# A change to a kernel

A Trainium2 kernel in Tile for eight cores. Each change is traced through the code before it is run; then its result is given, and at the end why.

## The inputs

From the reference program:

~~~python
D_MODEL = 1024
BATCH = 1
SEQ = 2048
DEPTH = 1
D_MIX = D_MODEL
A_HEADS = 4
A_HEAD_DIM = 128
A_WIDTH = A_HEADS * A_HEAD_DIM
SGU_CHUNK = 128
B_HEADS = 4
B_HEAD_V = 128
B_HEAD_K = 64
B_WIDTH_V = B_HEADS * B_HEAD_V
B_WIDTH_K = B_HEADS * B_HEAD_K
GATE_RANK = 16
GATE_TAU = 16.0
GLA_CHUNK = 64
OFF_U = 0
OFF_V = OFF_U + A_WIDTH
OFF_Q = OFF_V + A_WIDTH
OFF_K = OFF_Q + B_WIDTH_K
OFF_BV = OFF_K + B_WIDTH_K
OFF_G = OFF_BV + B_WIDTH_V
OFF_LR = OFF_G + B_WIDTH_V
D_IN = OFF_LR + GATE_RANK
D_FF = 2816
CONV_K = 3
EPS = 1e-6
kernel_name = "hybrid_sgu_gla_convffn_block"
_first_inputs = setup_float32
_narrow_inputs = setup_float32
~~~

The reference program's inputs, by name, type and shape, before any split over the cores:

~~~text
x: bfloat16 [1, 2048, 1024]
norm_mix_pre: bfloat16 [1, 1024]
w_in: bfloat16 [1, 1024, 2576]
sgu_ln_g: bfloat16 [1, 512]
sgu_ln_b: bfloat16 [1, 512]
sgu_w_s: bfloat16 [1, 4, 128, 128]
sgu_b: bfloat16 [1, 4, 128]
gla_w_gk: bfloat16 [1, 16, 256]
gla_b_gk: bfloat16 [1, 256]
gla_norm_g: bfloat16 [1, 128]
w_out: bfloat16 [1, 1024, 1024]
norm_mix_post: bfloat16 [1, 1024]
norm_ffn_pre: bfloat16 [1, 1024]
w_up: bfloat16 [1, 1024, 5632]
conv_w: bfloat16 [1, 3, 5632]
conv_b: bfloat16 [1, 5632]
w_down: bfloat16 [1, 2816, 1024]
norm_ffn_post: bfloat16 [1, 1024]
~~~

## The kernel

This version passes the check below.

~~~python
import numpy as np
import concourse.bass as bass
import concourse.tile as tile
from concourse import mybir
from concourse.libnrt import (
    TRN2_NUM_CORES_PER_NODE,
    PhysicalAddress,
    get_dma_mask_from_physical,
    logical_to_physical_core_id,
)
BF = mybir.dt.bfloat16
F32 = mybir.dt.float32
I32 = mybir.dt.int32
ALU = mybir.AluOpType
AF = mybir.ActivationFunctionType
AX = mybir.AxisListType
ET = mybir.EngineType
NT = 2
P = 128
D = 1024
KO = 8
DFF = 2816
FT = 22
EPS = 1e-6
NW = 11
BIG = 1e18
NF = 3
CS = ((0, 512), (512, 896), (896, 1024))
def input_shard_spec():
    return {"x": (None, ("core_a", "core_b", "hbm"), None)}
def kernel(tc, ins, outs):
    nc = tc.nc
    PE, V, S, G, SY = nc.tensor, nc.vector, nc.scalar, nc.gpsimd, nc.sync
    groups = [list(range(8))]
    ins = {k: v[tuple([slice(None)] * len(v.shape))] for k, v in ins.items()}
    x_in = ins["x"][0]
    w_in = ins["w_in"][0].rearrange("(ko p) c -> p ko c", p=P)
    w_out = ins["w_out"][0].rearrange("(ko p) c -> p ko c", p=P)
    w_up = ins["w_up"][0].rearrange("(ko p) c -> p ko c", p=P)
    w_dn = ins["w_down"][0].rearrange("(kt p) c -> p kt c", p=P)
    out = outs[0][0]
    prev = np.zeros((8, P, 24), np.float32)
    for r in range(8):
        prev[r, :, :r] = 1.0
        prev[r, :, 8 + r:16] = 1.0
        if r > 0:
            prev[r, :, 15 + r] = 1.0
    prev_d = nc.inline_tensor(prev, name="prevt")
    from contextlib import ExitStack
    with ExitStack() as es:
        cpool = es.enter_context(tc.sbuf_pool(name="const", bufs=1))
        wpool = es.enter_context(tc.sbuf_pool(name="w", bufs=NW))
        kpool = es.enter_context(tc.sbuf_pool(name="keep", bufs=1))
        pspool = es.enter_context(tc.psum_pool(name="ps", bufs=8))
        def ps(dt=F32, shape=(P, 512), nm="ps"):
            return pspool.tile(list(shape), dt, tag="ps", name=nm)
        es.enter_context(tc.manual_schedule(engines=None))
        x = kpool.tile([P, NT, D], BF, name="x")
        r0 = [cpool.tile([8, P], BF, name=f"r0{i}") for i in range(2)]
        wgk = cpool.tile([17, 256], BF, name="wgk")
        lrw = cpool.tile([P, KO, 16], BF, name="lrw")
        SY.dma_start(out=x[:, 0, :], in_=x_in[0:P, :])
        S.dma_start(out=r0[0][:], in_=ins["norm_mix_pre"][0].rearrange("(a b) -> a b", b=P))
        SY.dma_start(out=x[:, 1, :], in_=x_in[P:2 * P, :])
        S.dma_start(out=r0[1][:], in_=ins["norm_ffn_pre"][0].rearrange("(a b) -> a b", b=P))
        SY.dma_start(out=lrw[:], in_=w_in[:, :, 2560:2576])
        chunks = []
        for c0 in (1024, 1536, 512, 0, 2048):
            chunks.append(("in", c0))
        chunks.append(("out", 0))
        chunks.append(("out", 4))
        for i in range(11):
            chunks.append(("up", i))
        for i in range(6):
            chunks.append(("dn", i))
        wt = {}
        def load(i, after=None):
            kind, a = chunks[i]
            tl = wpool.tile([P, 4096], BF, tag="w", name=f"w{i}")
            dm = []
            if kind == "in":
                v = tl[:].rearrange("p (k c) -> p k c", k=8)
                n = 256 if i == 0 else 512
                for c, k0, k1 in (((256, 0, 4), (256, 4, 8), (0, 0, 8)) if i == 0 else ((0, 0, 8),)):
                    dm.append(SY.dma_start(out=v[:, k0:k1, c:c + n], in_=w_in[:, k0:k1, a + c:a + c + n]))
            elif kind == "out":
                v = tl[:].rearrange("p (k c) -> p k c", k=4)
                dm.append(SY.dma_start(out=v, in_=w_out[:, a:a + 4, :]))
            elif kind == "up":
                v = tl[:].rearrange("p (k h c) -> p k h c", k=8, h=2)
                for h in range(2):
                    dm.append(SY.dma_start(out=v[:, :, h, :],
                                           in_=w_up[:, :, h * DFF + a * 256:h * DFF + (a + 1) * 256]))
            else:
                n = min(4, FT - 4 * a)
                v = tl[:].rearrange("p (k c) -> p k c", k=4)
                dm.append(SY.dma_start(out=v[:, 0:n, :], in_=w_dn[:, 4 * a:4 * a + n, :]))
            wt[i] = v
            if after is not None:
                tc.add_manual_dep(dm[0].ins, after.ins.name,
                                  mybir.DependencyInfo(mybir.DependencyClass.Sync, mybir.DependencyReason.DATA),
                                  reason="the exchange goes ahead of this load")
        load(0)
        SY.dma_start(out=wgk[0:16, :], in_=ins["gla_w_gk"][0])
        SY.dma_start(out=wgk[16:17, :], in_=ins["gla_b_gk"])
        load(1)
        ws = cpool.tile([P, 4, P], BF, name="ws")
        SY.dma_start(out=ws[:], in_=ins["sgu_w_s"][0].rearrange("h t s -> t h s"))
        lng = cpool.tile([P, 512], BF, name="lng")
        SY.dma_start(out=lng[:], in_=ins["sgu_ln_g"].partition_broadcast(P))
        lnb = cpool.tile([P, 512], BF, name="lnb")
        SY.dma_start(out=lnb[:], in_=ins["sgu_ln_b"].partition_broadcast(P))
        load(2)
        pid = SY.partition_id()
        prev_s = cpool.tile([P, 24], F32, name="prev_s")
        SY.dma_start(out=prev_s[:], in_=prev_d[bass.ds(pid, 1), :, :].rearrange("o p f -> (o p) f"))
        gng = cpool.tile([1, P], BF, name="gng")
        SY.dma_start(out=gng[:], in_=ins["gla_norm_g"])
        load(3)
        bs = cpool.tile([P, 512], BF, name="bs")
        SY.dma_start(out=bs[:], in_=ins["sgu_b"].rearrange("o h t -> o (h t)").partition_broadcast(P))
        cw = ins["conv_w"][0].rearrange("i (f c) -> i f c", c=P)
        r1 = cpool.tile([88, P], BF, name="r1")
        SY.dma_start(out=r1[:], in_=ins["conv_w"][0, 0:2, :].rearrange("i (f c) -> (i f) c", c=P))
        r2 = cpool.tile([88, P], BF, name="r2")
        SY.dma_start(out=r2[0:44, :], in_=cw[2])
        SY.dma_start(out=r2[44:88, :], in_=ins["conv_b"][0].rearrange("(f c) -> f c", c=P))
        load(4)
        epsc = cpool.tile([P, 1], F32, name="epsc")
        V.memset(epsc[:], EPS)
        ones_f = cpool.tile([P, P], BF, name="ones_f")
        V.memset(ones_f[:], 1.0)
        onesr = cpool.tile([P, P], F32, name="onesr")
        V.memset(onesr[:], 1.0)
        sp0 = cpool.tile([P, 1], F32, name="sp0")
        S.activation(sp0[:], epsc[:], AF.Softplus)
        ident = cpool.tile([P, P], BF, name="ident")
        G.affine_select(out=ident[:], in_=ones_f[:], pattern=[[-1, P]], compare_op=ALU.is_equal,
                        fill=0.0, base=0, channel_multiplier=1)
        nhalf = cpool.tile([P, 4], F32, name="nhalf")
        G.memset(nhalf[:], -0.5)
        lrT = cpool.tile([17, NT * P], BF, name="lrT")
        G.memset(lrT[:], 1.0)
        tri = cpool.tile([P, P], BF, name="tri")
        G.affine_select(out=tri[:], in_=ones_f[:], pattern=[[1, P]], compare_op=ALU.is_ge,
                        fill=0.0, base=0, channel_multiplier=-1)
        ea = es.enter_context(ExitStack())
        apool = ea.enter_context(tc.sbuf_pool(name="act", bufs=1))
        spool = ea.enter_context(tc.sbuf_pool(name="small", bufs=2))
        attnT = [apool.tile([P, 4, P], BF, name=f"attnT{t}") for t in range(NT)]
        uab = apool.tile([P, 2, 256], BF, name="uab")
        sinb = apool.tile([P, 2, 256], BF, name="sinb")
        rec = kpool.tile([P, 8, 130], I32, name="rec")
        recb = rec[:].bitcast(BF)
        hal = kpool.tile([P, 8, KO], I32, name="hal")
        ccx = es.enter_context(ExitStack())
        cc = ccx.enter_context(tc.collective(replica_groups=groups, shared_outs=[rec[:], hal[:]], sems=2))
        rsem, hsem = cc.sems
        def keep_warm(n, dst):
            for _ in range(n):
                PE.matmul(dst[:, 0:P], ones_f[:], ones_f[:], start=True, stop=True)
        gcol = cpool.tile([P, 16], F32, name="gcol")
        gpre = gcol[:, 0:8]
        gffn = gcol[:, 8:16]
        hT = apool.tile([P, KO, NT * P], BF, name="hT")
        junk_s = apool.tile([P, D], BF, name="junk_s")
        junk_v = apool.tile([P, D], BF, name="junk_v")
        xtp = {}
        XS = (5, 6)
        def x_transpose(t):
            for g, (lo, hi) in enumerate(((0, XS[t]), (XS[t], 8))):
                tp = ps(BF, (P, 1024), f"xT{t}{g}")
                xtp[t, g] = tp[:].rearrange("p (k c) -> p k c", k=8)
                for k in range(lo, hi):
                    PE.transpose(xtp[t, g][:, k, :], x[:, t, k * P:(k + 1) * P], ident[:])
        msx = kpool.tile([P, 3], F32, name="msx")
        msxe = kpool.tile([P, NT], F32, name="msxe")
        plr = ps(nm="plr")
        keep_warm(18, plr)
        pt = ps(BF, (P, 1024), "r0T")
        PE.transpose(pt[:, 0:8], r0[0][:], ident[0:8, 0:8])
        V.tensor_copy(gcol[:, 0:8], pt[:, 0:8])
        S.activation(junk_s[:], x[:, 0, :], AF.Square, scale=1.0 / 32, accum_out=msx[:, 0:1])
        x_transpose(0)
        x_transpose(1)
        PE.transpose(pt[:, 8:16], r0[1][:], ident[0:8, 0:8])
        keep_warm(1, plr)
        rs = kpool.tile([P, NT], F32, name="rs")
        for t in range(NT):
            n = XS[t]
            V.tensor_tensor(hT[:, 0:n, t * P:(t + 1) * P], xtp[t, 0][:, 0:n, :],
                            gpre[:, 0:n].unsqueeze(2).to_broadcast([P, n, P]), ALU.mult)
            if t == 0:
                V.tensor_scalar(msxe[:, 0:1], msx[:, 0:1], EPS, None, ALU.add)
                G.tensor_tensor(rs[:, 0:1], msxe[:, 0:1], nhalf[:, 0:1], ALU.pow)
            for k in range(n, 8):
                S.activation(hT[:, k, t * P:(t + 1) * P], xtp[t, 1][:, k, :], AF.Copy, scale=gcol[:, k:k + 1])
        V.scalar_tensor_tensor(junk_v[:, 0:512], x[:, 1, 0:512], 1.0 / D, x[:, 1, 0:512], ALU.mult, ALU.mult,
                               accum_out=msx[:, 1:2])
        S.activation(junk_s[:, 0:512], x[:, 1, 512:], AF.Square, scale=1.0 / 32, accum_out=msx[:, 2:3])
        V.scalar_tensor_tensor(msxe[:, 1:2], msx[:, 1:2], EPS, msx[:, 2:3], ALU.add, ALU.add)
        G.tensor_tensor(rs[:, 1:2], msxe[:, 1:2], nhalf[:, 0:1], ALU.pow)
        rhi = kpool.tile([P, NT], BF, name="rhi")
        rlo = kpool.tile([P, NT], F32, name="rlo")
        dg = spool.tile([P, 2, NT, P], BF, name="dg", bufs=1)
        for t in range(NT):
            S.activation(dg[:, 0, t, :], ident[:], AF.Copy, scale=rs[:, t:t + 1])
        for t in range(NT):
            G.memset(attnT[t][:], 0.0)
        G.memset(uab[:], 0.0)
        G.memset(sinb[:], 0.0)
        wqk = wt[0]
        pk = ps(nm="pk")
        pq = ps(nm="pq")
        lrs = spool.tile([P, NT, 16], BF, name="lrs", bufs=1)
        for t in range(NT):
            for k in range(KO):
                PE.matmul(plr[:, t * 16:(t + 1) * 16], hT[:, k, t * P:(t + 1) * P], lrw[:, k, :],
                          start=k == 0, stop=k == KO - 1)
            for k4 in (0, 4):
                for m in range(2):
                    for k in range(k4, k4 + 4):
                        PE.matmul(pk[:, m * 256 + t * P:m * 256 + (t + 1) * P],
                                  wqk[:, k, 256 + m * P:256 + (m + 1) * P], hT[:, k, t * P:(t + 1) * P],
                                  start=(t, m, k) == (0, 0, 0), stop=(t, m, k) == (1, 1, KO - 1))
        V.tensor_tensor(lrs[:], plr[:, 0:32].rearrange("p (t c) -> p t c", t=NT),
                        rs[:].unsqueeze(2).to_broadcast([P, NT, 16]), ALU.mult)
        V.tensor_copy(rhi[:], rs[:])
        V.tensor_tensor(rlo[:], rs[:], rhi[:], ALU.subtract)
        for t in range(NT):
            S.activation(dg[:, 1, t, :], ident[:], AF.Copy, scale=rlo[:, t:t + 1])
        def q_mm(m, lo, hi):
            for k in range(lo, hi):
                PE.matmul(pq[:, m * 256:(m + 1) * 256], wqk[:, k, m * P:(m + 1) * P], hT[:, k, :],
                          start=k == 0, stop=k == KO - 1)
        q_mm(0, 0, 4)
        for t in range(NT):
            PE.transpose(pt[0:16, 16 + t * P:16 + (t + 1) * P], lrs[:, t, :], ident[:])
        V.tensor_copy(lrT[0:16, :], pt[0:16, 16:16 + NT * P])
        msx4 = kpool.tile([P, NT], F32, name="msx4")
        V.tensor_scalar(msx4[:], msxe[:], 4.0, None, ALU.mult)
        V.tensor_copy(gcol[:, 8:16], pt[:, 8:16])
        rsh = kpool.tile([P, NT], F32, name="rsh")
        V.tensor_scalar(rsh[:], rs[:], 0.5, None, ALU.mult)
        prs = ps(nm="prs")
        q_mm(0, 4, 8)
        for i in range(2):
            PE.matmul(prs[:, 0:256], ones_f[:], dg[:, i].rearrange("p t i -> p (t i)"), start=i == 0, stop=i == 1)
        rsb = apool.tile([P, 256], F32, name="rsb")
        S.activation(rsb[:], prs[:, 0:256], AF.Copy)
        rsb2 = rsb[:].unsqueeze(1).to_broadcast([P, 2, 256])
        pg = ps(nm="pg")
        for t in range(NT):
            PE.matmul(pg[:, t * 256:(t + 1) * 256], lrT[:, t * P:(t + 1) * P], wgk[:], start=True, stop=True)
        gk = apool.tile([P, NT, 256], BF, name="gk")
        S.activation(gk[:].rearrange("p t f -> p (t f)"), pg[:], AF.Softplus, scale=-1.0)
        S.activation(sp0[:], gk[:, 0, 0:1], AF.Exp, scale=-1.0)
        q_mm(1, 0, 8)
        kT = apool.tile([P, 4, P], BF, name="kT")
        V.tensor_tensor(kT[:].rearrange("p (m t) i -> p m (t i)", m=2), pk[:].rearrange("p (m n) -> p m n", m=2),
                        rsb2, ALU.mult)
        pb = ps(nm="pb")
        for m in range(2):
            for t in range(NT):
                PE.matmul(pb[:, (m * 2 + t) * P:(m * 2 + t + 1) * P], gk[:, t, m * P:(m + 1) * P], tri[:],
                          start=True, stop=True)
        bT = apool.tile([P, 4, P], F32, name="bT")
        V.tensor_copy(bT[:].rearrange("p a i -> p (a i)"), pb[:])
        nb = apool.tile([P, 6], F32, name="nb")
        V.tensor_scalar(nb[:, 0:4], bT[:, :, P - 1], -1.0 / 16, None, ALU.mult)
        nbv = nb[:, 0:4].rearrange("p (m t) -> p m t", t=2)
        V.tensor_tensor(nb[:, 4:6], nbv[:, :, 0], nbv[:, :, 1], ALU.add)
        ed = apool.tile([P, 4, P], BF, name="ed")
        for a in (0, 2, 1, 3):
            S.activation(ed[:, a, :], bT[:, a, :], AF.Exp, scale=1.0 / 16, bias=nb[:, a:a + 1])
        pd = apool.tile([P, 4], F32, name="pd")
        S.activation(pd[:], nb[:, 0:4], AF.Exp)
        pay = apool.tile([P, 130], I32, name="pay")
        S.activation(pay[:, 128:130].bitcast(F32), nb[:, 4:6], AF.Exp)
        qT = apool.tile([P, 4, P], BF, name="qT")
        V.scalar_tensor_tensor(qT[:].rearrange("p (m t) i -> p m (t i)", m=2),
                               pq[:].rearrange("p (m n) -> p m n", m=2), 0.125, rsb2, ALU.mult, ALU.mult)
        kdT = apool.tile([P, 4, P], BF, name="kdT")
        V.tensor_tensor(kdT[:], kT[:], ed[:], ALU.mult)
        cen = bT[:].rearrange("p a (b i) -> p a b i", i=32)
        dks = []
        for b in range(4):
            n = 32 * (b + 1)
            dk = spool.tile([P, 4, n], F32, tag=f"dk{b}", name=f"dk{b}", bufs=1)
            G.tensor_tensor(dk[:], bT[:, :, 0:n], cen[:, :, b, 15:16].to_broadcast([P, 4, n]), ALU.subtract)
            dks.append(dk)
        vb = apool.tile([P, NT, 512], BF, name="vb")
        pkd = ps(BF, (P, 1024), "pkd")
        kd = apool.tile([P, 4, P], BF, name="kd")
        pvs = {}
        def vb_mm(t, lo, hi):
            if lo == 0:
                pvs[t] = ps(nm=f"pv{t}")
            for k in range(lo, hi):
                PE.matmul(pvs[t][:], hT[:, k, t * P:(t + 1) * P], wt[1][:, k, :], start=k == 0, stop=k == KO - 1)
            if hi == KO:
                S.activation(vb[:, t, :], pvs[t][:], AF.Copy, scale=rs[:, t:t + 1])
        vb_mm(0, 0, 8)
        vb_mm(1, 0, 4)
        for a in range(4):
            PE.transpose(pkd[:, a * P:(a + 1) * P], kdT[:, a, :], ident[:])
        vb_mm(1, 4, 8)
        V.tensor_copy(kd[:].rearrange("p a f -> p (a f)"), pkd[:, 0:512])
        pU, pW = ps(nm="pU"), ps(nm="pW")
        upd = apool.tile([P, 512], F32, name="upd")
        def state_mm(dst, t):
            for m in range(2):
                PE.matmul(dst[:, m * 256:(m + 1) * 256], kd[:, 2 * m + t, :], vb[:, t, m * 256:(m + 1) * 256],
                          start=True, stop=True)
        state_mm(pU, 0)
        dq = apool.tile([P, 4, P], F32, name="dq")
        for a in range(4):
            V.tensor_tensor(dq[:, a, :].rearrange("p (b i) -> p b i", i=32), cen[:, a],
                            cen[:, a, :, 15:16].to_broadcast([P, 4, 32]), ALU.subtract)
        for m in range(2):
            V.tensor_scalar(upd[:, m * 256:(m + 1) * 256], pU[:, m * 256:(m + 1) * 256], pd[:, 2 * m + 1:2 * m + 2], None,
                            ALU.mult)
        eb = apool.tile([P, 4, P], BF, name="eb")
        S.activation(eb[:], bT[:], AF.Exp, scale=-1.0 / 16)
        S.activation(dks[0][:], dks[0][:], AF.Exp, scale=1.0 / 16)
        S.activation(dks[1][:], dks[1][:], AF.Exp, scale=1.0 / 16)
        S.activation(dq[:], dq[:], AF.Exp, scale=-1.0 / 16)
        S.activation(dks[2][:], dks[2][:], AF.Exp, scale=1.0 / 16)
        va = apool.tile([P, NT, 512], BF, name="va")
        pva = [None, None]
        def va_mm(t, lo, hi):
            if lo == 0:
                pva[t] = ps(nm=f"pva{t}")
            for k in range(lo, hi):
                PE.matmul(pva[t][:], hT[:, k, t * P:(t + 1) * P], wt[2][:, k, :], start=k == 0, stop=k == KO - 1)
        qi = apool.tile([P, 4, P], BF, name="qi")
        V.tensor_tensor(qi[:], qT[:], eb[:], ALU.mult)
        qg = apool.tile([P, 2, P], BF, name="qg")
        for m in range(2):
            G.tensor_scalar(qg[:, m, :], qi[:, 2 * m + 1, :], pd[:, 2 * m:2 * m + 1], None, ALU.mult)
        qc = apool.tile([P, 4, P], BF, name="qc")
        kc = [apool.tile([P, 4, 32 * (b + 1)], BF, name=f"kc{b}") for b in range(4)]
        def kc_op(b):
            V.scalar_tensor_tensor(kc[b][:], dks[b][:], BIG, kT[:, :, 0:32 * (b + 1)], ALU.min, ALU.mult)
        va_mm(1, 0, 4)
        state_mm(pW, 1)
        va_mm(1, 4, 8)
        payL = pay[:].bitcast(BF)[:, 0:256].rearrange("p (m v) -> p m v", m=2)
        def head_of(t_, s):
            return t_[s * 64:(s + 1) * 64, :].rearrange("p (m s v) -> p m s v", m=2, s=2)[:, :, s, :]
        for s in range(2):
            V.tensor_tensor(payL[s * 64:(s + 1) * 64], head_of(pW, s), head_of(upd, s), ALU.add)
        V.scalar_tensor_tensor(qc[:], dq[:], BIG, qT[:], ALU.min, ALU.mult)
        cc.remote_dma_broadcast_einops(rec[:], pay[:], remote_sem=rsem, repeat="R p f -> S p R f")
        sent1 = cc.last_trigger
        cc.wait_inc(rsem, 16, acquire=[rec[:]])
        load(5, after=sent1)
        load(6)
        load(7)
        gpost = cpool.tile([P, D], BF, name="gpost")
        SY.dma_start(out=gpost[:], in_=ins["norm_mix_post"].partition_broadcast(P))
        gfpost = cpool.tile([P, D], BF, name="gfpost")
        SY.dma_start(out=gfpost[:], in_=ins["norm_ffn_post"].partition_broadcast(P))
        gfc = cpool.tile([P, 8], BF, name="gfc")
        SY.dma_start(out=gfc[:], in_=ins["norm_ffn_post"][0].rearrange("(a p) -> p a", p=P))
        for i in range(8, NW):
            load(i)
        S.activation(dks[3][:], dks[3][:], AF.Exp, scale=1.0 / 16)
        for s in range(2):
            S.activation(uab[s * 64:(s + 1) * 64, :, s * P:(s + 1) * P], head_of(pU, s), AF.Copy)
        S.activation(sp0[:], dks[3][:, 0, 0:1], AF.Gelu)
        for b in range(4):
            kc_op(b)
        cwT = cpool.tile([P, 2, 88], F32, name="cwT")
        gngc = cpool.tile([P, 1], F32, name="gngc")
        def conv_params():
            pc = ps(BF, (P, 1024), "pc")
            for i, r in enumerate((r1, r2)):
                PE.transpose(pc[:, i * 88:(i + 1) * 88], r[:], ident[0:88, 0:88])
            return pc
        pws = ps(BF, (P, 1024), "pws")
        wsT = cpool.tile([P, 4, P], BF, name="wsT")
        for h in range(4):
            PE.transpose(pws[:, h * P:(h + 1) * P], ws[:, h, :], ident[:])
        PE.transpose(pws[:, 512:513], gng[:], ident[0:1, 0:1])
        V.tensor_copy(gngc[:], pws[:, 512:513])
        V.tensor_tensor(wsT[:], pws[:, 0:512].rearrange("p (h t) -> p h t", h=4),
                        tri[:].unsqueeze(1).to_broadcast([P, 4, P]), ALU.mult)
        vgs, vst = {}, {}
        def va_gelu(t):
            vgs[t] = spool.tile([P, 512], F32, tag="vg", name=f"vg{t}", bufs=2)
            vs = vst[t] = spool.tile([P, 5], F32, tag="vs", name=f"vs{t}")
            S.activation(vgs[t][:], pva[t][:], AF.Gelu, scale=rs[:, t:t + 1], accum_out=vs[:, 0:1])
            V.tensor_scalar(vs[:, 4:5], vs[:, 0:1], -512 ** -1.5, None, ALU.mult)
            V.tensor_scalar(vs[:, 1:2], vs[:, 0:1], -1.0 / 512, None, ALU.mult)
            S.activation(junk_s[:, 512 * t:512 * t + 512], vgs[t][:], AF.Square, bias=vs[:, 4:5], scale=512 ** -0.5, accum_out=vs[:, 2:3])
        def va_norm(t):
            vs = vst[t]
            V.tensor_scalar(vs[:, 2:3], vs[:, 2:3], EPS, None, ALU.add)
            G.tensor_tensor(vs[:, 3:4], vs[:, 2:3], nhalf[:, 0:1], ALU.pow)
        vos = {}
        vns = {}
        def va_center(t):
            vs = vst[t]
            vns[t] = spool.tile([P, 512], BF, tag="vn", name=f"vn{t}", bufs=2)
            V.tensor_scalar(vns[t][:], vgs[t][:], vs[:, 1:2], vs[:, 3:4], ALU.add, ALU.mult)
        def va_gain(t):
            vo = vos[t] = spool.tile([P, 512], BF, tag="vo", name=f"vo{t}", bufs=2)
            V.tensor_tensor(vo[:], vns[t][:], lng[:], ALU.mult)
        def va_add(t):
            V.tensor_tensor(va[:, t, :], vos[t][:], lnb[:], ALU.add)
        uT = apool.tile([P, NT, 4, P], BF, name="uT")
        pus, us = {}, {}
        def u_mm(t):
            pus[t] = ps(nm=f"puT{t}")
            for m in range(4):
                for k in range(KO):
                    PE.matmul(pus[t][:, m * P:(m + 1) * P], wt[3][:, k, m * P:(m + 1) * P],
                              hT[:, k, t * P:(t + 1) * P], start=k == 0, stop=k == KO - 1)
        def us_op(t):
            us[t] = spool.tile([P, 4, P], F32, tag="us", name=f"us{t}", bufs=2)
            V.tensor_tensor(us[t][:], pus[t][:].rearrange("p (m i) -> p m i", m=4),
                            rsb[:, t * P:(t + 1) * P].unsqueeze(1).to_broadcast([P, 4, P]), ALU.mult)
        def u_act(t):
            S.activation(uT[:, t, :, :], us[t][:], AF.Gelu)
        pavs = {}
        def attn_mm(t):
            pavs[t] = [ps(nm=f"pa{t}{s}")[:, 0:256].rearrange("p (m i) -> p m i", m=2) for s in range(2)]
            for b in range(4):
                n = 32 * (b + 1)
                for m in range(2):
                    for s in range(2):
                        pr = slice(s * 64, (s + 1) * 64)
                        PE.matmul(pavs[t][s][0:n, m, 32 * b:32 * b + 32], kc[b][pr, 2 * m + t, :],
                                  qc[pr, 2 * m + t, 32 * b:32 * b + 32], start=True, stop=True)
        def attn_mask(t, pieces=range(8)):
            av = attnT[t][:].rearrange("p (m s) i -> p m s i", s=2)
            for b, s in ((i // 2, i % 2) for i in pieces):
                    n = 32 * (b + 1)
                    V.tensor_tensor(av[0:n, :, s, 32 * b:32 * b + 32], pavs[t][s][0:n, :, 32 * b:32 * b + 32],
                                    tri[0:n, 32 * b:32 * b + 32].unsqueeze(1).to_broadcast([n, 2, 32]), ALU.mult)
        sg = apool.tile([P, NT, 512], BF, name="sg")
        pgos, ths = {}, {}
        def g_mm(t, lo, hi):
            if lo == 0:
                pgos[t] = ps(nm=f"pgo{t}")
            for k in range(lo, hi):
                PE.matmul(pgos[t][:], hT[:, k, t * P:(t + 1) * P], wt[4][:, k, :], start=k == 0, stop=k == KO - 1)
        def g_tanh(t):
            ths[t] = spool.tile([P, 512], F32, tag="th", name=f"th{t}", bufs=2)
            S.activation(ths[t][:], pgos[t][:], AF.Tanh, scale=rsh[:, t:t + 1])
        def g_gate(t):
            V.scalar_tensor_tensor(sg[:, t, :], ths[t][:], 1.0, pgos[t][:], ALU.add, ALU.mult)
        oT = apool.tile([P, KO, NT * P], BF, name="oT")
        pzs, pos, orr, zbs = {}, {}, {}, {}
        def z_mm(t):
            pz = pzs[t] = ps(nm=f"pz{t}")
            for h in range(4):
                PE.matmul(pz[:, h * P:(h + 1) * P], va[:, t, h * P:(h + 1) * P], wsT[:, h, :], start=h == 0, stop=h == 3)
        def z_add(t):
            zbs[t] = spool.tile([P, 4, P], BF, tag="zb", name=f"zb{t}", bufs=2)
            V.tensor_tensor(zbs[t][:].rearrange("p h i -> p (h i)"), pzs[t][:], bs[:], ALU.add)
        def z_out(t):
            V.tensor_tensor(oT[:, 0:4, t * P:(t + 1) * P], zbs[t][:], uT[:, t, :, :], ALU.mult)
        def po_attn(t):
            po = pos[t] = ps(nm=f"po{t}")
            for h in range(4):
                PE.matmul(po[:, h * P:(h + 1) * P], attnT[t][:, h, :], vb[:, t, h * P:(h + 1) * P],
                          start=h == 0, stop=False)
        def po_u(m):
            PE.matmul(pos[1][:, m * 256:(m + 1) * 256], qi[:, 2 * m + 1, :], uab[:, m, :], start=False, stop=False)
        def po_s(t, m):
            PE.matmul(pos[t][:, m * 256:(m + 1) * 256], qg[:, m, :] if t else qi[:, 2 * m, :], sinb[:, m, :],
                      start=False, stop=m == 1)
        osss = {}
        def po_norm(t):
            oss = osss[t] = spool.tile([P, 4], F32, tag="oss", name=f"oss{t}")
            for h in range(4):
                osq = spool.tile([P, P], BF, tag="osq", name=f"osq{t}{h}")
                S.activation(osq[:], pos[t][:, h * P:(h + 1) * P], AF.Square, scale=128 ** -0.5, accum_out=oss[:, h:h + 1])
        def po_rstd(t):
            oa = spool.tile([P, 4], F32, tag="oa", name=f"oa{t}")
            orr[t] = spool.tile([P, 4], F32, tag="orr", name=f"orr{t}")
            V.tensor_scalar(oa[:], osss[t][:], EPS, msx4[:, t:t + 1], ALU.add, ALU.mult)
            G.tensor_tensor(orr[t][:], oa[:], nhalf[:], ALU.pow)
        ogs, odg = {}, {}
        def gla_og(t):
            ogs[t] = spool.tile([P, 512], BF, tag="og", name=f"og{t}", bufs=2)
            V.tensor_tensor(ogs[t][:], pos[t][:], sg[:, t, :], ALU.mult)
        def gla_diag(t, e, hs):
            if t not in odg:
                odg[t] = spool.tile([P, 4, P], BF, tag="odg", name=f"odg{t}", bufs=2)
            for h in hs:
                if e is not S:
                    e.tensor_scalar(odg[t][:, h, :], ident[:], orr[t][:, h:h + 1], None, ALU.mult)
                else:
                    S.activation(odg[t][:, h, :], ident[:], AF.Copy, scale=orr[t][:, h:h + 1])
        pots = {}
        def gla_tail(t):
            pot = pots[t] = ps(nm=f"pot{t}")
            for h in range(4):
                PE.matmul(pot[:, h * P:(h + 1) * P], ogs[t][:, h * P:(h + 1) * P], odg[t][:, h, :], start=True, stop=True)
        def gla_out(t):
            pot = pots[t]
            for q in range(2):
                S.activation(oT[:, 4 + 2 * q:6 + 2 * q, t * P:(t + 1) * P],
                             pot[:, q * 256:(q + 1) * 256].rearrange("p (h i) -> p h i", h=2), AF.Copy, scale=gngc[:])
        x1 = kpool.tile([P, NT, D], F32, name="x1")
        m2 = kpool.tile([P, NT, D], BF, name="m2")
        h2T = kpool.tile([P, KO, 2 + NT * P], BF, name="h2T")
        pm = {0: [None] * 3, 1: [None] * 3}
        def out_mm(t, half, n):
            lo, hi = CS[n]
            if half == 0:
                pm[t][n] = ps(nm=f"pm{t}{n}")[:, 0:hi - lo]
            for k in range(4):
                PE.matmul(pm[t][n], oT[:, 4 * half + k, t * P:(t + 1) * P], wt[5 + half][:, k, lo:hi],
                          start=half == 0 and k == 0, stop=half == 1 and k == 3)
        mn = [kpool.tile([P, 8], F32, name=f"mn{t}") for t in range(NT)]
        sw = [kpool.tile([P, 7], F32, name=f"sw{t}") for t in range(NT)]
        sv = [kpool.tile([P, 7], F32, name=f"sv{t}") for t in range(NT)]
        for t in range(NT):
            G.memset(sw[t][:], 1.0)
            G.tensor_copy(sv[t][:, 6:7], msxe[:, t:t + 1])
        dgs = [[kpool.tile([P, P], BF, name=f"dg{t}{i}") for i in range(2)] for t in range(NT)]
        def mix_sq(t, n):
            lo, hi = CS[n]
            jj = junk_s[:, lo:hi]
            S.activation(jj, pm[t][n], AF.Square, scale=1.0 / 32, accum_out=mn[t][:, n:n + 1])
        lastp = {1: 0, 0: 2}
        def mix_r01(t):
            a = mn[t]
            i, j = [i for i in range(3) if i != lastp[t]]
            V.scalar_tensor_tensor(a[:, 3:4], a[:, i:i + 1], EPS, a[:, j:j + 1], ALU.add, ALU.add)
        def mix_r(t):
            a = mn[t]
            V.tensor_tensor(a[:, 4:5], a[:, lastp[t]:lastp[t] + 1], a[:, 3:4], ALU.add)
            G.tensor_tensor(sw[t][:, 3:7:3], a[:, 4:5].to_broadcast([P, 2]), nhalf[:, 0:2], ALU.pow)
        def mix_m2(t, n):
            lo, hi = CS[n]
            V.tensor_tensor(m2[:, t, lo:hi], pm[t][n], gpost[:, lo:hi], ALU.mult)
        def mix_d(t, n):
            lo, hi = CS[n]
            jj = junk_s[:, lo:hi]
            S.activation(jj, m2[:, t, lo:hi], AF.Square, scale=1.0 / 32, accum_out=sv[t][:, n:n + 1])
        def mix_dv(t, n):
            lo, hi = CS[n]
            jj = junk_v[:, lo:hi]
            V.scalar_tensor_tensor(jj, m2[:, t, lo:hi], 1.0 / D, m2[:, t, lo:hi], ALU.mult, ALU.mult,
                                   accum_out=sv[t][:, n:n + 1])
        mp = apool.tile([P, 512], BF, name="mp")
        def mix_p(t):
            G.tensor_tensor(mp[:], m2[:, t, 0:512], x[:, t, 0:512], ALU.mult)
        def mix_cs(t):
            V.tensor_scalar(junk_v[:, 0:512], mp[:], 2.0 / D, 0.0, ALU.mult, ALU.add, accum_out=sv[t][:, 3:4])
        def mix_c(t, n):
            lo, hi = CS[n]
            jj = junk_v[:, lo:hi]
            V.scalar_tensor_tensor(jj, m2[:, t, lo:hi], 2.0 / D, x[:, t, lo:hi], ALU.mult, ALU.mult,
                                   accum_out=sv[t][:, 3 + n:4 + n])
        def mix_diag(t):
            a = mn[t]
            r = sw[t][:, 3:4]
            so = spool.tile([P, 7], F32, tag="so", name=f"so{t}")
            V.tensor_tensor_scan(so[:], sw[t][:], sv[t][:], 0.0, ALU.mult, ALU.add)
            G.tensor_tensor(a[:, 5:6], so[:, 6:7], nhalf[:, 0:1], ALU.pow)
            V.tensor_scalar(dgs[t][0][:], ident[:], a[:, 5:6], None, ALU.mult)
            V.tensor_scalar(dgs[t][1][:], ident[:], a[:, 5:6], r, ALU.mult, ALU.mult)
        h2ps = {}
        def h2_mm(t):
            for g in range(2):
                tp = h2ps[t, g] = ps(nm=f"h2T{t}{g}")
                for k in range(4 * g, 4 * g + 4):
                    d = tp[:, (k % 4) * P:(k % 4 + 1) * P]
                    PE.matmul(d, x[:, t, k * P:(k + 1) * P], dgs[t][0][:], start=k % 4 == 0, stop=False)
                for k in range(4 * g, 4 * g + 4):
                    d = tp[:, (k % 4) * P:(k % 4 + 1) * P]
                    PE.matmul(d, m2[:, t, k * P:(k + 1) * P], dgs[t][1][:], start=False, stop=k % 4 == 3)
        def h2_out(t):
            h2_out_s(t)
            h2_out_v(t)
        def h2_out_s(t):
            for k in range(4):
                S.activation(h2T[:, k, 2 + t * P:2 + (t + 1) * P], h2ps[t, 0][:, k * P:(k + 1) * P], AF.Copy,
                             scale=gcol[:, 8 + k:9 + k])
        def h2_out_v(t):
            V.tensor_tensor(h2T[:, 4:8, 2 + t * P:2 + (t + 1) * P], h2ps[t, 1][:].rearrange("p (k c) -> p k c", k=4),
                            gffn[:, 4:8].unsqueeze(2).to_broadcast([P, 4, P]), ALU.mult)
        va_gelu(1)
        va_mm(0, 0, 8)
        attn_mm(1)
        attn_mm(0)
        attn_mask(1)
        va_norm(1)
        va_gelu(0)
        decm = spool.tile([P, 2, 8], F32, name="decm")
        pvb = prev_s[:, 0:8].unsqueeze(1).to_broadcast([P, 2, 8])
        recd = rec[:].bitcast(F32)[:, :, 128:130]
        V.tensor_tensor(decm[:], recd.rearrange("p r m -> p m r"), pvb, ALU.mult)
        attn_mask(0, (0,))
        V.tensor_tensor(decm[:], decm[:], prev_s[:, 8:16].unsqueeze(1).to_broadcast([P, 2, 8]), ALU.add)
        suf = spool.tile([P, 2, 8], F32, name="suf")
        V.memset(suf[:, :, 7:8], 1.0)
        for m in range(2):
            V.tensor_tensor_scan(suf[:, m, 0:7][:, ::-1], decm[:, m, 1:8][:, ::-1], onesr[:, 0:7], 1.0, ALU.mult, ALU.mult)
        swm = spool.tile([P, 2, 8], F32, name="swm")
        V.tensor_tensor(swm[:], suf[:], pvb, ALU.mult)
        sp_ = apool.tile([P, 7, P], F32, name="sp_")
        G.tensor_tensor(sp_[:], recb[:, 0:7, P:2 * P], swm[:, 1, 0:7].unsqueeze(2).to_broadcast([P, 7, P]), ALU.mult)
        G.tensor_tensor(sp_[:, 0:3, :], sp_[:, 0:3, :], sp_[:, 3:6, :], ALU.add)
        G.tensor_tensor(sp_[:, 0, :], sp_[:, 0, :], sp_[:, 6, :], ALU.add)
        G.tensor_tensor(sp_[:, 0, :], sp_[:, 0, :], sp_[:, 1, :], ALU.add)
        for s in range(2):
            pr = slice(s * 64, (s + 1) * 64)
            G.tensor_tensor(sinb[pr, 1, s * P:(s + 1) * P], sp_[pr, 0, :], sp_[pr, 2, :], ALU.add)
        va_norm(0)
        sin = apool.tile([P, P], F32, name="sin")
        attn_mask(0, (1,))
        V.tensor_scalar(sin[:], recb[:, 0, 0:P], swm[:, 0, 0:1], None, ALU.mult)
        attn_mask(0, (2,))
        for r in range(1, 6):
            V.scalar_tensor_tensor(sin[:], recb[:, r, 0:P], swm[:, 0, r:r + 1], sin[:], ALU.mult, ALU.add)
            attn_mask(0, (r + 2,))
            if r == 3:
                va_center(1)
                va_gain(1)
            if r == 5:
                va_add(1)
        for s in range(2):
            pr = slice(s * 64, (s + 1) * 64)
            V.scalar_tensor_tensor(sinb[pr, 0, s * P:(s + 1) * P], recb[pr, 6, 0:P], swm[pr, 0, 6:7], sin[pr, :],
                                   ALU.mult, ALU.add)
        u_mm(1)
        g_mm(1, 0, 8)
        g_tanh(1)
        us_op(1)
        u_act(1)
        u_mm(0)
        us_op(0)
        z_mm(1)
        z_add(1)
        po_attn(1)
        po_u(0)
        po_u(1)
        po_s(1, 0)
        po_attn(0)
        po_s(1, 1)
        po_norm(1)
        po_s(0, 0)
        po_s(0, 1)
        po_norm(0)
        u_act(0)
        va_center(0)
        po_rstd(1)
        z_out(1)
        g_gate(1)
        gla_og(1)
        po_rstd(0)
        g_mm(0, 0, 8)
        gla_diag(1, V, (0, 1))
        gla_diag(1, S, (2, 3))
        g_tanh(0)
        va_gain(0)
        va_add(0)
        out_mm(1, 0, 0)
        g_gate(0)
        gla_diag(0, G, (3, 1))
        gla_og(0)
        gla_tail(1)
        gla_out(1)
        gla_diag(0, S, (0, 2))
        out_mm(1, 0, 1)
        out_mm(1, 0, 2)
        z_mm(0)
        z_add(0)
        z_out(0)
        out_mm(1, 1, 0)
        gla_tail(0)
        gla_out(0)
        mix_m2(1, 0)
        out_mm(1, 1, 1)
        mix_sq(1, 1)
        mix_c(1, 0)
        out_mm(1, 1, 2)
        mix_sq(1, 2)
        mix_sq(1, 0)
        mix_m2(1, 1)
        mix_m2(1, 2)
        mix_d(1, 0)
        mix_r01(1)
        mix_r(1)
        mix_c(1, 1)
        mix_d(1, 1)
        mix_c(1, 2)
        mix_dv(1, 2)
        out_mm(0, 0, 0)
        out_mm(0, 0, 1)
        out_mm(0, 0, 2)
        mix_diag(1)
        out_mm(0, 1, 0)
        mix_sq(0, 0)
        mix_m2(0, 0)
        out_mm(0, 1, 1)
        mix_sq(0, 1)
        mix_p(0)
        mix_m2(0, 1)
        mix_r01(0)
        h2_mm(1)
        h2_out_s(1)
        h2_out_v(1)
        out_mm(0, 1, 2)
        pc = conv_params()
        mix_sq(0, 2)
        hp = kpool.tile([P, KO], I32, name="hp")
        V.tensor_copy(hp[:].bitcast(BF).rearrange("p (k c) -> p k c", k=KO), h2T[:, :, 2 * P:2 * P + 2])
        cc.remote_dma_broadcast_einops(hal[:], hp[:], remote_sem=hsem, repeat="R p f -> S p R f")
        sent2 = cc.last_trigger
        cc.wait_inc(hsem, 16, acquire=[hal[:]])
        ccx.close()
        mix_r(0)
        mix_c(0, 1)
        load(NW, after=sent2)
        for i in range(NW + 1, NW + 7):
            load(i)
        mix_m2(0, 2)
        mix_d(0, 0)
        mix_d(0, 1)
        mix_d(0, 2)
        mix_cs(0)
        mix_c(0, 2)
        mix_diag(0)
        V.tensor_copy(cwT[:].rearrange("p a f -> p (a f)"), pc[:, 0:176])
        NN = NT * P
        pps = {}
        def up(f, lo, hi, first, last, halves=(0, 1), ks=range(KO)):
            c, o = 7 + f // 2, (f % 2) * P
            for h in halves:
                if (f, h) not in pps:
                    pps[f, h] = ps(nm=f"up{f}_{h}")
                for k in ks:
                    PE.matmul(pps[f, h][:, lo:hi], wt[c][:, k, h, o:o + P], h2T[:, k, lo:hi],
                              start=first and k == 0, stop=last and k == KO - 1)
        for f in range(NF):
            up(f, 2 + P, 2 + NN, True, False, (0, 1) if f < NF - 1 else (0,))
        halb = hal[:].bitcast(BF)
        ht = kpool.tile([P, 16, 8], F32, name="ht")
        V.tensor_tensor(ht[:], halb.rearrange("p r c -> p c r"), prev_s[:, 16:24].unsqueeze(1).to_broadcast([P, 16, 8]),
                        ALU.mult)
        hr = kpool.tile([P, 16], F32, name="hr")
        V.tensor_reduce(hr[:], ht[:], AX.X, ALU.add)
        V.tensor_copy(h2T[:, :, 0:2], hr[:].rearrange("p (k c) -> p k c", c=2))
        h2_mm(0)
        up(NF - 1, 2 + P, 2 + NN, True, False, (1,))
        h2_out(0)
        S.activation(sp0[:], msxe[:, 0:1], AF.Gelu_apprx_tanh)
        for t in (1, 0):
            G.tensor_scalar(x1[:, t, :], m2[:, t, :], sw[t][:, 3:4], None, ALU.mult)
            G.tensor_tensor(x1[:, t, :], x1[:, t, :], x[:, t, :], ALU.add)
        ea.close()
        apool = es.enter_context(tc.sbuf_pool(name="ffn", bufs=1, reuse_waits="tile"))
        spool = es.enter_context(tc.sbuf_pool(name="small2", bufs=3, reuse_waits="tile"))
        aT = apool.tile([P, FT, NN], BF, name="aT")
        fin = [apool.tile([P, 7, n], BF, name=f"fin{i}") for i, n in enumerate((D, 512, 512))]
        ge_in = {}
        def gate(f):
            res = ge_in.pop(f)
            ge = spool.tile([P, NN], BF, tag="ge", name=f"ge{f}", bufs=3)
            S.activation(ge[:], res[0][:], AF.Gelu_apprx_tanh)
            V.tensor_tensor(aT[:, f, :], ge[:], res[1][:], ALU.mult)
        for f in range(FT):
            res = []
            if f == 0:
                for ks in (range(0, 4), range(4, 8)):
                    up(f, 0, 2 + P, False, True, ks=ks)
            else:
                up(f, 0, 2 + (P if f < NF else NN), f >= NF, True)
            for h in range(2):
                col = h * FT + f
                pp = pps[f, h]
                y0 = spool.tile([P, NN], F32, tag="y0", name=f"y0_{f}_{h}", bufs=4)
                S.activation(y0[:], pp[:, 2:NN + 2], AF.Identity, bias=cwT[:, 1, 44 + col:45 + col],
                             scale=cwT[:, 1, col:col + 1])
                y1 = spool.tile([P, NN], F32, tag="y1", name=f"y1_{f}_{h}", bufs=4)
                V.scalar_tensor_tensor(y1[:], pp[:, 1:NN + 1], cwT[:, 0, 44 + col:45 + col], y0[:], ALU.mult, ALU.add)
                y2 = spool.tile([P, NN], BF, tag="y2", name=f"y2_{f}_{h}", bufs=6)
                V.scalar_tensor_tensor(y2[:], pp[:, 0:NN], cwT[:, 0, col:col + 1], y1[:], ALU.mult, ALU.add)
                res.append(y2)
            ge_in[f] = res
            if f > 0:
                gate(f - 1)
            if f % 2 == 1 and NW + 7 + f // 2 < len(chunks):
                load(NW + 7 + f // 2)
        gate(FT - 1)
        sp1 = spool.tile([P, 1], F32, name="sp1", bufs=1)
        S.activation(sp1[:], msxe[:, 0:1], AF.Sqrt)
        x1p = apool.tile([P, 2, 512], F32, name="x1p")
        for g in range(2):
            for h in range(2):
                SY.dma_start(out=x1p[h:P:2, g, :], in_=x1[g * 64:(g + 1) * 64, 1, h * 512:(h + 1) * 512])
        cc = ccx.enter_context(tc.collective(replica_groups=groups, shared_outs=[f_[:] for f_ in fin], sems=15))
        og = out.rearrange("(r s q) (h c) -> s (q h) r c", s=4, q=64, h=2)
        outv = [out.rearrange("(r t p) d -> t p r d", t=NT, p=P)[0], og[2], og[3]]
        pairs = ([1, 2], [4, 5], [3], [6, 7])
        arrivals = [[(4 * i + j, rs_) for j, rs_ in enumerate(pairs)] for i in range(2)]
        arrivals.append([(r + 7, [r]) for r in (1, 2, 4, 5, 6, 3, 7)])
        early = (1, 2, 4)
        via = [{}, {}, {7: 5}]
        full = [(0, D), (0, 512), (0, 512)]
        cols = [((0, D),), ((0, 512),), ((0, 256), (256, 512))]
        def gather_rank0(t, src):
            for arm in tc.SwitchCoreId([ET.Pool, ET.SP, ET.Activation][:3 if t == 2 else 2], n=2 * TRN2_NUM_CORES_PER_NODE):
                node = arm.node_id_4 & 1
                rank = arm.logical % 8
                base = arm.logical - rank
                def phys(r):
                    return logical_to_physical_core_id(base + r, node, trn_type="TRN2")
                def mask(a, b):
                    return get_dma_mask_from_physical(phys(a), phys(b))
                def hop(r):
                    return via[t].get(r, r)
                def pieces(r):
                    return cols[t] if t < 2 or r in early else full[t:]
                def send(r, to, src_ap, lo, hi):
                    sem = cc.sems[[s_ for s_, rs_ in arrivals[t] if r in rs_][0]]
                    pa = PhysicalAddress.from_phys(phys(to))
                    cc.remote_dma(fin[t][:, r - 1, lo:hi], src_ap, remote_sem=sem, pid=pa.pnc, routing_id=pa.rid,
                                  dma_engine_mask=mask(rank, to))
                if rank == 0:
                    cc.wait_entry_barrier(synchronizes=[fin[t][:]])
                    SY.dma_start(out=outv[t][:, 0, :], in_=src)
                    for i, (sem, rs_) in enumerate(arrivals[t]):
                        n = sum(bin(mask(hop(r), 0)).count("1") * len(pieces(r)) for r in rs_)
                        part = fin[t][:, rs_[0] - 1:rs_[-1], :]
                        cc.wait_inc(cc.sems[sem], n, acquire=[part])
                        e = S if t == 2 and i % 2 == 0 else SY
                        e.dma_start(out=outv[t][:, rs_[0]:rs_[-1] + 1, :], in_=part)
                else:
                    for lo, hi in pieces(rank):
                        send(rank, via[t].get(rank, 0), src[:, lo:hi], lo, hi)
                    for sem, rs_ in arrivals[t]:
                        if hop(rs_[0]) == rank != rs_[0]:
                            part = fin[t][:, rs_[0] - 1, :]
                            cc.wait_inc(cc.sems[sem], bin(mask(rs_[0], rank)).count("1"), acquire=[part])
                            send(rs_[0], 0, part, *full[t])
        a0 = spool.tile([P, 8], F32, name="fa", bufs=1)
        fm = spool.tile([P, D], F32, name="fm", bufs=1)
        ot = apool.tile([P, D], BF, name="ot")
        pd_ = [ps(nm=f"pdn{n}")[:, 0:hi - lo] for n, (lo, hi) in enumerate(CS)]
        for n, (lo, hi) in enumerate(CS):
            for f in range(FT):
                PE.matmul(pd_[n], aT[:, f, 0:P], wt[18 + f // 4][:, f % 4, lo:hi], start=f == 0, stop=f == FT - 1)
            jj = spool.tile([P, hi - lo], BF, name=f"fj{n}", bufs=1)
            S.activation(jj[:], pd_[n], AF.Square, scale=1.0 / 32, accum_out=a0[:, n:n + 1])
            V.tensor_tensor(fm[:, lo:hi], pd_[n], gfpost[:, lo:hi], ALU.mult)
        V.scalar_tensor_tensor(a0[:, 3:4], a0[:, 0:1], EPS, a0[:, 1:2], ALU.add, ALU.add)
        S.activation(a0[:, 5:6], a0[:, 2:3], AF.Sqrt, bias=a0[:, 3:4])
        V.reciprocal(a0[:, 4:5], a0[:, 5:6])
        V.scalar_tensor_tensor(ot[:], fm[:], a0[:, 4:5], x1[:, 0, :], ALU.mult, ALU.add)
        gather_rank0(0, ot[:])
        gf = gfc[:].rearrange("p (h j) -> p j h", h=2)
        BL = (((0, 0), (0, 1), (1, 0), (1, 1)), ((2, 0), (2, 1), (3, 0)), ((3, 1),))
        yb, sq, sr, ogs2, py, tz, ms = {}, {}, {}, {}, {}, {}, {}
        for g in range(2):
            yb[g] = spool.tile([P, 4, 64, 2], BF, name=f"yb{g}", bufs=1)
            sq[g] = spool.tile([P, 8, 64, 2], BF, name=f"sq{g}", bufs=1)
            sr[g] = spool.tile([P, 2], F32, name=f"sr{g}", bufs=1)
            ogs2[g] = apool.tile([P, 512], BF, name=f"og{g}")
            py[g] = [ps(nm=f"py{g}{n}")[:, 0:64 * len(b)].rearrange("p (b q) -> p b q", q=64) for n, b in enumerate(BL)]
            tz[g] = ps(nm=f"tz{g}")
            ms[g] = ps(nm=f"ms{g}")[:, 0:1]
        def down(g, n, fs=range(FT), bs_=None):
            t0 = P + 64 * g
            for i, (j, h) in enumerate(BL[n]):
                if bs_ is not None and i not in bs_:
                    continue
                c = (j + 4 * h) * P
                for f in fs:
                    PE.matmul(py[g][n][:, i, :], wt[18 + f // 4][:, f % 4, c:c + P], aT[:, f, t0:t0 + 64],
                              start=f == 0, stop=f == FT - 1)
        def squares(g, n):
            i0 = sum(len(b) for b in BL[:n])
            nb = len(BL[n])
            S.activation(sq[g][:, i0:i0 + nb], py[g][n].unsqueeze(3).to_broadcast([P, nb, 64, 2]), AF.Square, scale=1.0 / 32)
        def sums(g, n):
            i0 = sum(len(b) for b in BL[:n])
            for i in range(i0, i0 + len(BL[n])):
                PE.matmul(ms[g], sq[g][:, i].rearrange("p q h -> p (q h)"), ones_f[:, 0:1], start=i == 0, stop=i == 7)
        def scaled(g, n, i, j0, j1, h0, h1):
            nb = (j1 - j0) * (h1 - h0)
            V.tensor_tensor(yb[g][:, j0:j1, :, h0:h1].rearrange("p j q h -> p j h q"),
                            py[g][n][:, i:i + nb, :].rearrange("p (j h) q -> p j h q", h=h1 - h0),
                            gf[:, j0:j1, h0:h1].unsqueeze(3).to_broadcast([P, j1 - j0, h1 - h0, 64]), ALU.mult)
        def rows(g, j):
            PE.matmul(tz[g][:, j * P:(j + 1) * P], yb[g][:, j].rearrange("p q h -> p (q h)"), ident[:], start=True, stop=True)
        def evac(g, n):
            squares(g, n)
            for a in (((0, 0, 2, 0, 2),), ((0, 2, 3, 0, 2), (2, 3, 4, 0, 1)), ((0, 3, 4, 1, 2),))[n]:
                scaled(g, n, *a)
        def finish(g):
            sums(g, 2)
            S.activation(sr[g][:, 0:1], ms[g], AF.Sqrt, bias=epsc[:])
            rows(g, 3)
            V.reciprocal(sr[g][:, 1:2], sr[g][:, 0:1])
            for lo, hi in cols[1 + g]:
                V.scalar_tensor_tensor(ogs2[g][:, lo:hi], tz[g][:, lo:hi], sr[g][:, 1:2], x1p[:, g, lo:hi],
                                       ALU.mult, ALU.add)
            gather_rank0(1 + g, ogs2[g][:])
        down(0, 0)
        evac(0, 0)
        down(0, 1)
        evac(0, 1)
        down(0, 2)
        evac(0, 2)
        rows(0, 0)
        rows(0, 1)
        sums(0, 0)
        down(1, 0, bs_=(0, 1))
        rows(0, 2)
        sums(0, 1)
        finish(0)
        down(1, 0, bs_=(2, 3))
        evac(1, 0)
        down(1, 1)
        evac(1, 1)
        rows(1, 0)
        rows(1, 1)
        sums(1, 0)
        down(1, 2, range(FT - 3))
        sums(1, 1)
        down(1, 2, range(FT - 3, FT))
        evac(1, 2)
        rows(1, 2)
        finish(1)
        ccx.close()
~~~

## The check

Each version is built for the chip and then run in the instruction-level simulator with its race detector on. The run must end, and the outputs must be finite and agree with the reference within bounds. A version can fail by a data race, a semaphore race, a deadlock, NaN or inf, wrong values, a read of memory that it has not written, or a refusal by the build. The simulator fills memory that was never written with NaN and refuses most reads of bytes that still belong to an earlier tile. Tile gives a tile its slot at its first write; tiles of one tag take their slots in the order in which the code first writes them, while other ready work may be reordered; a deadlock over slots is found when the kernel is built. The race detector takes semaphore waits and drains, with what follows from them, as order. Queue order serves between TensorE's matmuls and transposes, except in the row-tile case below; on another engine it does not order a compute instruction's write after an earlier compute instruction's read, whatever the distance. It also counts as data races, when nothing orders them, two engines on one PSUM bank and 32-partition quadrant, reads included; two matmuls from different row tiles of one tiling mode into one bank and quadrant; and two Pool instructions in which different Q7 cores both read or both write the same 16 partitions, the cores being counted from each operand's start partition. A wait on an engine's compute instruction covers its earlier compute instructions. Most reads of SBUF or PSUM bytes last written under another tensor's name are refused, padding included.

## Change 1, to the kernel above

~~~diff
--- before.py
+++ after.py
@@ -498,7 +498,7 @@
         pots = {}
         def gla_tail(t):
             pot = pots[t] = ps(nm=f"pot{t}")
-            for h in range(4):
+            for h in (2, 3, 0, 1):
                 PE.matmul(pot[:, h * P:(h + 1) * P], ogs[t][:, h * P:(h + 1) * P], odg[t][:, h, :], start=True, stop=True)
         def gla_out(t):
             pot = pots[t]
@@ -649,7 +649,6 @@
         po_s(0, 0)
         po_s(0, 1)
         po_norm(0)
-        u_act(0)
         va_center(0)
         po_rstd(1)
         z_out(1)
@@ -659,6 +658,7 @@
         g_mm(0, 0, 8)
         gla_diag(1, V, (0, 1))
         gla_diag(1, S, (2, 3))
+        u_act(0)
         g_tanh(0)
         va_gain(0)
         va_add(0)
@@ -729,7 +729,7 @@
         mix_cs(0)
         mix_c(0, 2)
         mix_diag(0)
-        V.tensor_copy(cwT[:].rearrange("p a f -> p (a f)"), pc[:, 0:176])
+        S.activation(cwT[:].rearrange("p a f -> p (a f)"), pc[:, 0:176], AF.Copy)
         NN = NT * P
         pps = {}
         def up(f, lo, hi, first, last, halves=(0, 1), ks=range(KO)):
@@ -741,7 +741,11 @@
                     PE.matmul(pps[f, h][:, lo:hi], wt[c][:, k, h, o:o + P], h2T[:, k, lo:hi],
                               start=first and k == 0, stop=last and k == KO - 1)
         for f in range(NF):
-            up(f, 2 + P, 2 + NN, True, False, (0, 1) if f < NF - 1 else (0,))
+            up(f, 2 + P, 2 + NN, True, False)
+        raw = kpool.tile([P, 2, 2 + NN], F32, name="raw")
+        for h in range(2):
+            S.activation(raw[:, h, 2 + P:], pps[0, h][:, 2 + P:2 + NN], AF.Copy)
+        S.activation(sp0[:], msxe[:, 0:1], AF.Gelu_apprx_tanh)
         halb = hal[:].bitcast(BF)
         ht = kpool.tile([P, 16, 8], F32, name="ht")
         V.tensor_tensor(ht[:], halb.rearrange("p r c -> p c r"), prev_s[:, 16:24].unsqueeze(1).to_broadcast([P, 16, 8]),
@@ -750,9 +754,11 @@
         V.tensor_reduce(hr[:], ht[:], AX.X, ALU.add)
         V.tensor_copy(h2T[:, :, 0:2], hr[:].rearrange("p (k c) -> p k c", c=2))
         h2_mm(0)
-        up(NF - 1, 2 + P, 2 + NN, True, False, (1,))
+        up(NF, 2 + P, 2 + NN, True, False, (0,))
         h2_out(0)
-        S.activation(sp0[:], msxe[:, 0:1], AF.Gelu_apprx_tanh)
+        pps[NF, 1] = h2ps[0, 0]
+        for h in range(2):
+            pps[0, h] = h2ps[0, 1][:, 256 * h:256 * h + 256]
         for t in (1, 0):
             G.tensor_scalar(x1[:, t, :], m2[:, t, :], sw[t][:, 3:4], None, ALU.mult)
             G.tensor_tensor(x1[:, t, :], x1[:, t, :], x[:, t, :], ALU.add)
@@ -770,13 +776,15 @@
         for f in range(FT):
             res = []
             if f == 0:
-                for ks in (range(0, 4), range(4, 8)):
-                    up(f, 0, 2 + P, False, True, ks=ks)
+                up(f, 0, 2 + P, True, True)
+                S.activation(raw[:, :, 0:2 + P], h2ps[0, 1][:].rearrange("p (h c) -> p h c", h=2)[:, :, 0:2 + P], AF.Copy)
             else:
-                up(f, 0, 2 + (P if f < NF else NN), f >= NF, True)
+                for h in range(2):
+                    filled = 2 * f + h <= 2 * NF
+                    up(f, 0, 2 + (P if filled else NN), not filled, True, (h,))
             for h in range(2):
                 col = h * FT + f
-                pp = pps[f, h]
+                pp = pps[f, h] if f else raw[:, h, :]
                 y0 = spool.tile([P, NN], F32, tag="y0", name=f"y0_{f}_{h}", bufs=4)
                 S.activation(y0[:], pp[:, 2:NN + 2], AF.Identity, bias=cwT[:, 1, 44 + col:45 + col],
                              scale=cwT[:, 1, col:col + 1])
~~~

### Trace

1. The hunks, in order.
 - `gla_tail`: head order becomes 2, 3, 0, 1. Touches the `pot` bank, `ogs`, `odg`.
 - `u_act(0)` moves from after `po_norm(0)` to after `gla_diag(1, S, (2, 3))`. Touches `us[0]`, `uT[:, 0]`.
 - The copy of `pc` into `cwT` moves from VectorE to ScalarE.
 - The first `up` loop now fills both halves for f = 0, 1, 2. New `raw` [P, 2, 258] F32 in `kpool`; ScalarE copies columns 130:258 of `pps[0, h]` into it; the Gelu warm-up on `sp0` moves here.
 - `up(NF, ..., (0,))` replaces `up(NF - 1, ..., (1,))`. `pps[3, 1]` becomes `h2ps[0, 0]`; `pps[0, h]` becomes slices of `h2ps[0, 1]`.
 - The FFN loop: f = 0 is computed with start into the slices and copied into `raw[:, :, 0:130]`; other f pick `filled` per half; `pp` for f = 0 is `raw[:, h, :]`.

2. Head order. Each matmul has `start=True, stop=True` on its own 128 columns, so a later start clears bits but no data, and nothing accumulates. For t=1, `gla_diag` writes heads 0, 1 on VectorE and 2, 3 on ScalarE; for t=0, GpSimd writes 3, 1 and ScalarE 0, 2. All four precede the `gla_tail(t)` call. Closed.

3. Does anything between the old and new place of `u_act(0)` need `uT[:, 0]`? Its reader is `z_out(0)`, far later; `z_out(1)` reads t = 1. `us[0]` was written by `us_op(0)`, which also ended the use of `pus[0]`. ScalarE's new predecessor, `gla_diag(1, S, ...)`, waits for `orr[1]` from `po_rstd(1)`, which needs `po_norm(1)`, already earlier on ScalarE. No wait runs back to `u_act(0)`. The tag `us` has two slots for two tiles. Closed.

4. The `pc` copy. ScalarE reads bf16 from PSUM and writes F32 to SBUF; the Trainium skill's PSUM page allows reads of any dtype at element alignment. All 176 columns were written by the two transposes of 88. Readers of `cwT` come in the FFN loop. Closed by `S.activation(cwT..., pc[:, 0:176], AF.Copy)`, which stands before those readers.

5. PSUM slots: is there a cycle? First writes in order: pm00, pm01, pm02, h2T10, h2T11, pc, up0_0, up0_1, up1_0, up1_1, up2_0, up2_1, h2T00, h2T01, up3_0. With eight slots, up1_0 to h2T01 take, as they come free, the slots of pm00 to pm02, h2T10, h2T11 and pc, and up3_0 follows up0_0.
 The pm tiles end with `mix_m2(0, n)` and `mix_sq(0, n)`, the h2T1 tiles with `h2_out_s(1)` and `h2_out_v(1)`, and pc with step 4's copy, all earlier in code. The last read of the tile up0_0 is now the copy into `raw`, since the name `pps[0, 0]` is rebound before any later use. That copy waits only for `up(0, ...)` on TensorE.
 So live tiles at up3_0 are up1 (2), up2 (2), h2T00 and h2T01 (2): six, plus itself seven.

6. Can ScalarE block TensorE there? ScalarE's order is the `mix_d(0, n)` calls, the `pc` copy, two `raw` copies, the warm-up, then `h2_out_s(0)`. The `mix_d` calls wait on VectorE's `mix_m2(0, n)`, which waits on the finished `out_mm(0, ...)`. The raw copies wait on `up(0)`, whose inputs are `h2T` of t = 1 and `wt[7]`. `h2_mm(0)` waits on `mix_diag(0)`, which needs `sv[0]` from those earlier instructions. No edge returns from `h2_mm(0)` or up3_0 to the raw copies. Closed, no cycle.

7. The first fills. `up(3, 130, 258, True, False, (0,))` uses c = 7 + 1 = 8, o = 128; `wt[8]` is among the first eleven loads. Its reads are t = 1 columns of `h2T`, already written. The start clears the bank's bits in all four quadrants, so a later no-start write on columns 0:130 overwrites at k = 0 and adds after, as the PSUM page states.

8. The loop by hand.
 - f = 0: `up(0, 0, 130, True, True)`. h = 0 writes h2T01 columns 0:130 over all eight k, then h = 1 starts at 256:386. The second start clears bits of a group already complete; data stays. The two groups do not interleave, because `for h in halves` is outermost.
 - f = 1, 2: 2f + h is 2 to 5, filled, columns 0:130 without start.
 - f = 3: h = 0 gives 6, filled. h = 1 gives 7 > 6, so 0:258 with start into h2T00.
 - f = 21: a fresh tile, full width, start.
 Every column 0:258 of each (f, h) is covered once.

9. Is h2T01 still being read when f = 0 writes it? `h2_out_v(0)` reads it on VectorE and f = 0's matmuls follow on the same tile, so Tile records the write after read and waits. These matmuls also need `h2T[:, 4:8, 2:130]`, the output of that same instruction. For h2T00, ScalarE's `h2_out_s` reads precede the f = 3 matmuls in the same tracked way. The copy from h2T01 is ScalarE after TensorE on a tracked tile, and no other writer of that bank comes before its release. No bank collision.

10. `raw` contents. Columns 130:258 come from the old up0 tiles, 0:130 from the slices; all 258 are written before `pp[:, 2:258]`, `pp[:, 1:257]` and `pp[:, 0:256]` read. The source view `(h c)` with h = 2 gives [P, 2, 256][:, :, 0:130], matching the destination [P, 2, 130]. F32 Copy loses nothing. VectorE's two SBUF inputs, `raw` and `y0`, both start at partition 0, so no quadrant mismatch. Closed.

11. Later slots: up4_0 after up0_1, up4_1 after h2T01 (done at f = 0), up5_0 after up1_0, up5_1 after up1_1, up6_0 and up6_1 after up2, up7_0 after up3_0, up7_1 after h2T00 (used until f = 3). Each old tile is read out earlier in code. `load(19)` at f = 3 takes w8's slot after `up(3)`, its last reader. Closed.

12. Space, in bytes padded to 32, with every first-phase pool open.
 - w: 11 × 8192 = 90112.
 - const: 14080.
 - keep: 26976 + 2080 for `raw` = 29056.
 - act: 49760.
 - small: 29952.
 Sum 212960. The SBUF page gives 224 − 16 = 208 KiB = 212992, leaving 32 bytes. It fits on this count, though the page says "≈208", and any further fixed reservation is not visible. After `ea.close()` the FFN pools need about 48 KiB and 25 KiB against 78 KiB freed, so that phase is no tighter.

13. No order, value or slot fault was found. The riskiest new access is f = 0's write into h2T01; it closes by the tracked read in `h2_out_v(0)` and by the copy to `raw` before release. The remaining exposure is the 32-byte margin of step 12. The forecast is a pass, with a build refusal for space as the main alternative.

Verdict before the run: it passes the check (chance of passing: 77 in 100).

### Result

The version was refused by the build.

~~~text
ValueError: Not enough space for pool "small" with 29.25 kb per partition, max_allocated=0 in MemoryType.SB. There was 29.125 kb per partition left
Pool allocated at kernel.py:166
~~~

## Why change 1 failed

Another version passed the same check. Against the failing version:

~~~diff
--- before.py
+++ after.py
@@ -164,7 +164,7 @@
         gffn = gcol[:, 8:16]
         hT = apool.tile([P, KO, NT * P], BF, name="hT")
         junk_s = apool.tile([P, D], BF, name="junk_s")
-        junk_v = apool.tile([P, D], BF, name="junk_v")
+        junk_v = apool.tile([P, 512], BF, name="junk_v")
         xtp = {}
         XS = (5, 6)
         def x_transpose(t):
@@ -545,7 +545,7 @@
             S.activation(jj, m2[:, t, lo:hi], AF.Square, scale=1.0 / 32, accum_out=sv[t][:, n:n + 1])
         def mix_dv(t, n):
             lo, hi = CS[n]
-            jj = junk_v[:, lo:hi]
+            jj = junk_v[:, 0:hi - lo]
             V.scalar_tensor_tensor(jj, m2[:, t, lo:hi], 1.0 / D, m2[:, t, lo:hi], ALU.mult, ALU.mult,
                                    accum_out=sv[t][:, n:n + 1])
         mp = apool.tile([P, 512], BF, name="mp")
@@ -555,7 +555,7 @@
             V.tensor_scalar(junk_v[:, 0:512], mp[:], 2.0 / D, 0.0, ALU.mult, ALU.add, accum_out=sv[t][:, 3:4])
         def mix_c(t, n):
             lo, hi = CS[n]
-            jj = junk_v[:, lo:hi]
+            jj = junk_v[:, 0:hi - lo]
             V.scalar_tensor_tensor(jj, m2[:, t, lo:hi], 2.0 / D, x[:, t, lo:hi], ALU.mult, ALU.mult,
                                    accum_out=sv[t][:, 3 + n:4 + n])
         def mix_diag(t):
@@ -741,7 +741,7 @@
                     PE.matmul(pps[f, h][:, lo:hi], wt[c][:, k, h, o:o + P], h2T[:, k, lo:hi],
                               start=first and k == 0, stop=last and k == KO - 1)
         for f in range(NF):
-            up(f, 2 + P, 2 + NN, True, False)
+            up(f, 2 + P, 2 + NN, True, f == 0)
         raw = kpool.tile([P, 2, 2 + NN], F32, name="raw")
         for h in range(2):
             S.activation(raw[:, h, 2 + P:], pps[0, h][:, 2 + P:2 + NN], AF.Copy)
~~~

The rule comes from the message: the pool "small" needs 29.25 kb, and 29.125 kb per partition is left. That is 29952 against 29824 bytes, 128 short.

The line that tips it is `raw = kpool.tile([P, 2, 2 + NN], F32, name="raw")`. It takes 2 × 258 × 4 = 2064 bytes, padded to 2080. It is first used late, but `kpool` is entered once and stays open beside "w", "const", "act" and "small", so `raw` counts while "small" is open.

Recounted from the printed shapes: w 90112, const 14080, keep 29056, act 49760, together 183008. With 29824 left, the usable space is 212832 bytes, 160 below 208 KiB. The printed lines do not show where those 160 go. Without `raw` the four pools take 180928, leaving 31904, so the version before the change fitted with 1952 to spare.

The repair cures the shortage: `junk_v = apool.tile([P, 512], BF, name="junk_v")` frees 1024 bytes, leaving 30848, or 896 spare. The slices `junk_v[:, 0:hi - lo]` keep `mix_dv` and `mix_c` inside the smaller tile. The widest range in `CS` is 512, `mix_cs` already used `0:512`, and no line reads `junk_v`. The other hunk, `up(f, 2 + P, 2 + NN, True, f == 0)`, only sets the stop flag on the first fill of f = 0; it allocates no SBUF and has no part in curing the shortage.

On a chip. The build refuses this version, so no program exists and nothing reaches a chip.

The trace in hindsight. Step 12 went wrong, though only in its limit. Its pool sums (90112, 14080, 29056, 49760, 29952, total 212960) recount exactly, and the message confirms 29952. It then took 208 KiB as the exact ceiling, "It fits on this count", with 32 bytes left. The SBUF page says only "≈208 KiB usable", and step 12 itself noted that.

The change adds 2080 bytes to a kernel already at 210880. A margin of 32 bytes, one padding unit, against an approximate limit was no ground for a pass; space was the leading risk. The message, added to the recounted pools, puts the real limit at 212832. The exact 160-byte difference could not be read from the printed lines, but the near-total use could.

Step 13 named this refusal as the main alternative, yet ranked it below a pass. The other steps were not contradicted by the run: the refusal came at pool allocation. The passing version, which keeps the PSUM reuse in `pps[NF, 1] = h2ps[0, 0]`, supports them, apart from one point that it changes. In the refused version `up(f, 2 + P, 2 + NN, True, False)` gives the first fill of f = 0 no stop, and no later matmul on those tiles gives one, since the names are rebound. The trace never examined that flag, and the printed runs do not show whether it mattered.

To carry over. When a change adds an SBUF tile to a pool that stays open for the whole kernel, add up every pool open at the fullest point. Treat a margin of tens of bytes against the page's approximate 208 KiB as a likely refusal.
